# A change to a kernel

A Trainium2 kernel in raw Bass. Each change is traced through the code before it is run; then its result is given, and at the end why.

## The inputs

From the reference program:

~~~python
D_MODEL = 2048
BATCH = 1
SEQ = 256
DEPTH = 2
CHUNK = 64
N_META = 16
ROPE_THETA = 500000.0
NORM_EPS = 1e-5
N_A_LAYERS = DEPTH // 2
N_B_LAYERS = DEPTH - N_A_LAYERS
A_HEADS = 8
A_HEAD_DIM = D_MODEL // (2 * A_HEADS)
A_ROT = A_HEAD_DIM // 4
A_QBLOCK = 128
B_HEAD_DIM = 64
B_Q_HEADS = D_MODEL // B_HEAD_DIM
B_KV_HEADS = 4
B_GROUP = B_Q_HEADS // B_KV_HEADS
B_ROT = B_HEAD_DIM // 4
WINDOW = 128
WINDOW_CHUNKS = WINDOW // CHUNK
DEPTH_2 = 1
Q_BLOCK = 128
SB_HEAD_DIM = 128
SB_WIDTH = D_MODEL // 4
SB_HEADS = SB_WIDTH // SB_HEAD_DIM
FOX_HEAD_DIM = 128
FOX_WIDTH = D_MODEL // 4
FOX_HEADS = FOX_WIDTH // FOX_HEAD_DIM
RWKV_HEAD_DIM = 64
RWKV_WIDTH = D_MODEL // 2
RWKV_HEADS = RWKV_WIDTH // RWKV_HEAD_DIM
DECAY_LORA = 64
AAA_LORA = 64
GATE_LORA = 160
RWKV_IN = 3 * RWKV_WIDTH + DECAY_LORA + AAA_LORA + GATE_LORA
N_BRANCHES = 3
N_IN = 3 * SB_WIDTH + 3 * FOX_WIDTH + FOX_HEADS + RWKV_IN + N_BRANCHES * D_MODEL
D_FF = 4 * D_MODEL
RMS_EPS = 1e-6
def setup_inputs(seed=0):
    out = dict(first_inputs(seed))
    for name, value in second_inputs(seed + 1).items():
        if name != "x":
            out[name + "_2"] = value
    return out
def setup_inputs(seed=0):
    import zlib
    import numpy as np
    out = dict(_drawn_inputs(seed))
    spreads = {}
    factors = {'a_lambda_k2': 3.162,
     'a_subln': 4.431,
     'kv_norm': 8.0,
     'b_norm': 8.0,
     'b_sinks': 8.0,
     'rwkv_k_k_2': 51.884,
     'rwkv_ln_w_2': 2.737,
     'rwkv_ln_b_2': 25.241}
    for name, (base, spread) in spreads.items():
        noise = np.random.default_rng([zlib.crc32(name.encode()), seed]).standard_normal(out[name].shape)
        drawn = base * np.exp(spread * noise) if base else spread * noise
        out[name] = jnp.asarray(drawn.astype(out[name].dtype))
    for name, factor in factors.items():
        out[name] = (out[name] * factor).astype(out[name].dtype)
    return out
~~~

## The kernel

This version passes the check below. Parts that the changes do not touch are left out, as marked.

~~~python
from contextlib import ExitStack
import concourse.bass as bass
import numpy as np
from concourse import mybir
ALU = mybir.AluOpType
ACT = mybir.ActivationFunctionType
F32 = mybir.dt.float32
F32R = mybir.dt.float32r
AX = mybir.AxisListType
D = 2048
SEQ = 256
META = 16
NT = SEQ + META
KT = D // 128
CHUNK = 64
TILE = 16 * 128
NEG = -1e30
HEADS_A = 8
# ... lines 19 to 29 left out
TILES = [("a", 8 * HEADS_A), ("a_out", 16), ("kv", 4), ("b", 8 * GROUPS_B), ("b_out", 16), ("zz", 33),
         ("rounds", 64), ("gates", 10), ("bc", 8), ("mix_out", 16), ("mlp", 2 * FF_TILES)]
FIRST = {}
for _name, _n in TILES:
    FIRST[_name] = sum(n for _, n in TILES[:len(FIRST)])
N_TILES = sum(n for _, n in TILES)
# ... lines 36 to 46 left out
C_AT, C_N = columns([("ident", 128), ("ones", 128), ("hones", 128), ("tri", 128), ("after", 128),
# ... lines 48 to 77 left out
def build(nc, w, x, params, consts, lora, out, spill):
    with ExitStack() as ctx:
# ... lines 80 to 89 left out
        og = sb("og", [128, KT, NT])
# ... lines 91 to 101 left out
        ps = ctx.enter_context(nc.psum_tensor("ps", [128, 8, 512], F32))
        def c(name, rows=128):
            a, b = C_AT[name]
            return C[0:rows, a:b]
# ... lines 106 to 122 left out
        x_in, cp_in, out_in = sem("x_in"), sem("cp_in"), sem("out_in")
        x_spilled, x_back = sem("x_spilled"), sem("x_back")
        eps_set = sem("eps_set")
        def phase(name, **steps):
            return {e: Steps(sem(f"{name}_{e}"), s.split()) for e, s in steps.items()}
        def done(phase_name, t, i=0, per=0):
            return FIRST[phase_name] + t + 1 + per * i
        def round_weights(act, phase_name, t, i=0, per=0):
            m = FIRST[phase_name] + t
            if m >= N_TILES:
                return
            act.wait_ge(raw_in[m % 2], 32 * (m // 2 + 1) + 16 * per * i)
            if m >= 2:
                act.wait_ge(tile_done, m - 1 + per * i)
            nc.scalar.activation(wh[:, m % 2, :, :].rearrange("p a b -> p (a b)"),
                                 raw[:, 2 * (m % 2):2 * (m % 2) + 2, :, :].rearrange("p a b c -> p (a b c)"),
                                 ACT.Copy)\
                .then_inc(hi_done, 1)
        def tile(pe, phase_name, t, i, per, parts, n, m=128, ready=None, late=()):
            q = FIRST[phase_name] + t
            slot = q % 2
            pe.wait_ge(hi_done, q + 1 + per * i)
            for acc, rh, rl, kts in parts:
                for kt in kts:
                    if ready is not None and kt % ready.size == 0:
                        pe.wait_ge(ready.V.sem, ready.V.at(f"l{kt // ready.size}"))
                    if kt == 12:
                        for steps, count in late:
                            pe.wait_ge(steps.sem, count)
                    nc.tensor.matmul(acc[0:m, 0:n], wh[:, slot, kt, 0:m], rh[:, kt, 0:n],
                                     start=(kt == kts[0]), stop=False)
                    nc.tensor.matmul(acc[0:m, 0:n], wh[:, slot, kt, 0:m], rl[:, kt, 0:n],
                                     start=False, stop=False)
            for acc, rh, rl, kts in parts:
                for kt in kts:
                    if kt % 8 == 0:
                        pe.wait_ge(lo_done, 2 * q + kt // 8 + 1 + 2 * per * i)
                    ins = nc.tensor.matmul(acc[0:m, 0:n], wl[:, slot, kt, 0:m], rh[:, kt, 0:n],
                                           start=False, stop=(kt == kts[-1]))
            return ins
        ALL = range(KT)
        def opening(pe, phase_name, acc, rh, rl, n, split, t=0):
            q = FIRST[phase_name] + t
            pe.wait_ge(hi_done, q + 1)
# ... lines 167 to 172 stand in the diff
                for kt in kts:
                    if kt % 8 == 0:
                        pe.wait_ge(lo_done, 2 * q + kt // 8 + 1)
                    ins = nc.tensor.matmul(acc[:, 0:n], wl[:, q % 2, kt, :], rh[:, kt, 0:n], start=False,
                                           stop=(kt == 15))
            return ins
        def opening_two(pe, phase_name, accs, rh, rl, n, split):
            for kts in (range(12), range(12, KT)):
                for t, acc in enumerate(accs):
                    q = FIRST[phase_name] + t
                    pe.wait_ge(hi_done, q + 1)
                    for kt in kts:
                        if t == 0 and kt % split.size == 0:
                            pe.wait_ge(split.V.sem, split.V.at(f"l{kt // split.size}"))
                        nc.tensor.matmul(acc[:, 0:n], wh[:, q % 2, kt, :], rh[:, kt, 0:n], start=(kt == 0), stop=False)
                        nc.tensor.matmul(acc[:, 0:n], wh[:, q % 2, kt, :], rl[:, kt, 0:n], start=False, stop=False)
                    for kt in kts:
                        if kt % 8 == 0:
                            pe.wait_ge(lo_done, 2 * q + kt // 8 + 1)
                        ins = nc.tensor.matmul(acc[:, 0:n], wl[:, q % 2, kt, :], rh[:, kt, 0:n], start=False,
                                               stop=(kt == 15))
                    if kts[-1] == KT - 1:
                        ins.then_inc(tile_done, 1)
        def part(pe, phase_name, t, k, acc, rh, rl, n):
            q = FIRST[phase_name] + t
            slot = q % 2
            if k == 0:
                pe.wait_ge(hi_done, q + 1)
            if k < 4:
                for kt in range(4 * k, 4 * k + 4):
                    nc.tensor.matmul(acc[:, 0:n], wh[:, slot, kt, :], rh[:, kt, 0:n], start=(kt == 0), stop=False)
                    ins = nc.tensor.matmul(acc[:, 0:n], wh[:, slot, kt, :], rl[:, kt, 0:n], start=False, stop=False)
            else:
                pe.wait_ge(lo_done, 2 * q + k - 3)
                for kt in range(8 * (k - 4), 8 * (k - 4) + 8):
                    ins = nc.tensor.matmul(acc[:, 0:n], wl[:, slot, kt, :], rh[:, kt, 0:n], start=False,
                                           stop=(kt == 15))
            return ins
        def first(i, t, split):
# ... lines 212 to 217 stand in the diff
                self.src, self.pair, self.n = src, pair, n
                s = phase(name, a="h0 h1 h2 h3", v="l0 l1 l2 l3")
                self.A, self.V = s["a"], s["v"]
            def act(self, eng, V, written):
                for k in range(4):
                    f = slice(4 * k, 4 * k + 4)
                    eng.wait_ge(V.sem, V.at(written[k]) if isinstance(written[k], str) else written[k])
                    nc.scalar.activation(self.pair[0][:, f, 0:self.n], self.src[:, f, 0:self.n], ACT.Copy)\
                        .then_inc(self.A.sem, self.A.step(f"h{k}"))
            def quarter_act(self, eng, V, count, k):
                f = slice(4 * k, 4 * k + 4)
                eng.wait_ge(V.sem, count)
                nc.scalar.activation(self.pair[0][:, f, 0:self.n], self.src[:, f, 0:self.n], ACT.Copy)\
                    .then_inc(self.A.sem, self.A.step(f"h{k}"))
            def quarter_dve(self, eng, k):
                self.dve(eng, range(k, k + 1))
            def dve(self, eng, quarters=range(4)):
                for k in quarters:
                    f = slice(4 * k, 4 * k + 4)
                    eng.wait_ge(self.A.sem, self.A.at(f"h{k}"))
                    nc.vector.tensor_tensor(self.pair[1][:, f, 0:self.n], self.src[:, f, 0:self.n],
                                            self.pair[0][:, f, 0:self.n].bitcast(F32), ALU.subtract)\
                        .then_inc(self.V.sem, self.V.step(f"l{k}"))
        class Norm:
            def __init__(self, name, src, n, eps_col, outs, residual=None, written=None, after=None):
                self.written, self.after = written, after
                self.src, self.n, self.eps_col, self.outs, self.residual = src, n, eps_col, outs, residual
                s = phase(name, a="sq0 sq1 sq2 sq3 root", t="s0 s1 s2 s3",
                          v="var rstd " + " ".join(
                              f"o{k}_{kt}" + (f" r{kt - 4}" if residual is not None and kt >= 4 else "")
                              for k in range(len(outs)) for kt in range(KT))
                          + (" r12 r13 r14 r15" if residual is not None else ""))
                self.A, self.T, self.V = s["a"], s["t"], s["v"]
                a = carve([("low", ARENA - 9 * NT), ("sq", 2, 4 * NT), ("rstd", NT)])
                self.rstd = a["rstd"][:, 0:n]
                self.sq = [a["sq"][:, k, :].rearrange("p (a b) -> p a b", a=4)[:, :, 0:n] for k in range(2)]
                self.last = f"r{KT - 1}" if residual is not None else f"o{len(outs) - 1}_{KT - 1}"
            def act(self, eng):
                for k in range(4):
# ... lines 257 to 262 left out
                    nc.scalar.activation(self.sq[k % 2], self.src[:, 4 * k:4 * k + 4, 0:self.n],
# ... lines 264 to 268 left out
                for k, (gain, dst, split) in enumerate(self.outs):
                    if split is not None:
                        split.act(eng, self.V, [f"o{k}_{4 * j + 3}" for j in range(4)])
# ... lines 272 to 279 left out
            def dve(self, eng):
# ... lines 281 to 294 left out
                for k, (gain, dst, split) in enumerate(self.outs):
                    if k:
                        eng.wait_ge(self.outs[k - 1][2].V.sem, self.outs[k - 1][2].V.at("l3"))
                    for kt in range(KT):
                        nc.vector.scalar_tensor_tensor(
                            out=dst[:, kt, 0:n], in0=self.src[:, kt, 0:n], scalar=p(gain, kt), in1=self.rstd,
                            op0=ALU.mult, op1=ALU.mult)\
                            .then_inc(V.sem, V.step(f"o{k}_{kt}"))
                        if self.residual is not None and kt >= 4:
                            residual(kt - 4)
                        if split is not None and kt % 4 == 3 and kt > 3:
                            eng.wait_ge(V.sem, V.at(f"o{k}_{kt - 4}"))
                            split.dve(eng, range(kt // 4 - 1, kt // 4))
                    if split is not None:
                        eng.wait_ge(V.sem, V.at(f"o{k}_{KT - 1}"))
# ... lines 310 to 347 left out
        class Factor:
# ... lines 349 to 379 left out
            def pe_all(self, eng):
                eng.wait_ge(self.V.sem, self.V.at("col"))
                for b, (cols, m) in enumerate(self.blocks):
                    ins = mm(self.out[:, cols], self.col[0:m, b:b + 1].to_broadcast([m, 128]),
                             c("ident", m)[:, 0:m])
                ins.then_inc(self.T.sem, self.T.step("all"))
        class TwoNorms:
# ... lines 387 to 397 left out
            def act(self, eng, kt):
# ... lines 399 to 406 left out
                nc.scalar.activation(og[:, kt, 0:n], x, ACT.Copy, scale=self.both[:, kt:kt + 1])\
                    .then_inc(A.sem, A.step(f"y{kt}"))
                eng.wait_ge(A.sem, A.at(f"y{kt}"))
                nc.scalar.activation(uh[:, kt, 0:n], og[:, kt, 0:n], ACT.Copy)\
                    .then_inc(A.sem, A.step(f"h{kt}"))
            def dve(self, eng, kt):
# ... lines 413 to 421 left out
                nc.vector.tensor_tensor(ul[:, kt, 0:n], og[:, kt, 0:n], uh[:, kt, 0:n].bitcast(F32), ALU.subtract)\
# ... lines 423 to 448 left out
            def pe_all(self, eng):
                eng.wait_ge(self.V.sem, self.V.at("col"))
                for k in range(4):
                    ins = mm(self.running[:, 128 * k:128 * k + 128], self.col[:, k:k + 1].to_broadcast([128, 128]),
                             c("ident"))
# ... lines 454 to 460 left out
            def dve_pair(self, eng):
# ... lines 462 to 467 left out
                def norm(k):
                    if k >= 2:
                        eng.wait_ge(V.sem, V.at(f"l_{k - 2}"))
                    nc.vector.tensor_tensor(self.normed(k), og[:, 4 * k:4 * k + 4, 0:n],
# ... lines 472 to 558 left out
        split_a = Split("split_a", og, (hh, hl), NT)
        norm_a = Norm("norm_a", xT, NT, 0, [("a", og, split_a)], after="a")
# ... lines 561 to 600 left out
        def attn_a_pe(pe):
# ... lines 602 to 604 left out
            lower, upper = slice(0, 64), slice(64, 128)
            for i in range(HEADS_A):
                for t in range(7):
                    acc = ps[:, t % 2, :]
                    if t >= 2 or i:
                        pe.wait_ge(A.sem, A.at(freed[t], i if t >= 2 else i - 1))
                    if t or not i:
                        if t == 6:
                            attn_a_scores(pe, i, lower, upper)
                        tile(pe, "a", 8 * i + t, 0, 0, [(acc, hh, hl, ALL)], NT,
                             ready=first(i, t, split_a)).then_inc(tile_done, 1)
                    else:
                        for piece in range(6):
                            if piece == 2:
                                attn_a_sum(pe, i - 1)
                            ins = part(pe, "a", 8 * i, piece, acc, hh, hl, NT)
                        ins.then_inc(tile_done, 1)
                pe.wait_ge(A.sem, A.at("v1", i))
                for piece in range(4):
                    part(pe, "a", 8 * i + 7, piece, ps[:, 1, :], hh, hl, NT)
                pe.wait_ge(V.sem, V.at("wm", i))
                nc.tensor.transpose(ps[:, 2, 0:128], p0[:, 0, META:144], c("ident"))
                nc.tensor.transpose(ps[:, 2, 128:256], p1[:, 0, META:144], c("ident"))
                nc.tensor.transpose(ps[:, 2, 256:384], p1[:, 0, 144:NT], c("ident"))
                nc.tensor.transpose(ps[0:META, 3, 0:128], p0[:, 0, 0:META], c("ident"))
                nc.tensor.transpose(ps[0:META, 3, 128:256], p1[:, 0, 0:META], c("ident"))
                nc.tensor.transpose(ps[0:META, 3, 256:NT], pm[0:META, 0, :], c("ident", META)[:, 0:META])\
                    .then_inc(T.sem, T.step("wt"))
                for piece in (4, 5):
                    ins = part(pe, "a", 8 * i + 7, piece, ps[:, 1, :], hh, hl, NT)
                ins.then_inc(tile_done, 1)
                pe.wait_ge(A.sem, A.at("wT", i))
                pe.wait_ge(V.sem, V.at("wTm", i))
                for d in range(2):
                    o = ps[:, 6 + d, :]
                    f = slice(128 * d, 128 * d + 128)
                    mm(o[:, 0:NT], v[0:META, 2, f], fa["wTm"][0:META, :], stop=False)
                    mm(o[:, 0:256], v[:, 0, f], fa["wT"][:, 0:256], start=False, stop=False)
# ... lines 643 to 649 stand in the diff
            pe.wait_ge(V.sem, V.at("qadd", i))
            for a in range(2):
                o = ps[:, 4 + a, :]
                def scores(rows, query, keys, at):
                    return nc.tensor.matmul(o[rows, at + keys.start:at + keys.stop], q[:, a, query], k[:, a, keys],
                                            start=True, stop=True, skip_group_check=True)
                scores(slice(0, 128), slice(0, 128), slice(0, 80), 0)
                scores(slice(0, 128), slice(128, 256), slice(0, 208), BLOCK1)
                scores(upper, upper, slice(80, 144), 0)
                scores(upper, slice(192, 256), slice(208, NT), BLOCK1)
                ins = scores(slice(0, META), slice(256, NT), slice(0, META), META_Q)
            ins\
                .then_inc(T.sem, T.step("scores"))
            pe.wait_ge(A.sem, A.at("v1", i))
            if i:
                pe.wait_ge(V.sem, V.at("var", i - 1))
            for tok in range(2):
                for d in range(2):
                    nc.tensor.transpose(ps[:, 2, 256 * tok + 128 * d:256 * tok + 128 * d + 128],
                                        fa["vT"][:, d, 128 * tok:128 * tok + 128], c("ident"))
            for d in range(2):
                ins = nc.tensor.transpose(ps[0:META, 3, 128 * d:128 * d + 128], fa["vT"][:, d, 256:NT], c("ident"))
            ins\
                .then_inc(T.sem, T.step("vt"))
        def attn_a_act(act):
            A, T, V = SA["a"], SA["t"], SA["v"]
            for i in range(HEADS_A):
                ends = i == HEADS_A - 1
                for t in range(2):
                    act.wait_ge(tile_done, done("a", 8 * i + t))
                    if i:
                        act.wait_ge(T.sem, T.at("scores", i - 1))
                    nc.scalar.activation(fa["k"][:, t, 0:META], ps[:, t, 256:NT], ACT.Copy)
                    nc.scalar.activation(fa["k"][:, t, META:NT], ps[:, t, 0:256], ACT.Copy)\
                        .then_inc(A.sem, A.step(f"k{t}"))
                    round_weights(act, "a", 8 * i + t + 2)
                for t in range(2):
                    act.wait_ge(tile_done, done("a", 8 * i + 2 + t))
# ... lines 688 to 722 left out
                if ends:
                    split_ao.quarter_act(act, V, V.at("og1", 1), 0)
                    act.wait_ge(eps_set, 6)
# ... lines 726 to 731 left out
                if ends:
# ... lines 733 to 737 left out
            round_weights(act, "a_out", 1)
            split_ao.quarter_act(act, V, V.at("og1", HEADS_A - 1), 3)
        def attn_a_dve(dve):
# ... lines 741 to 762 left out
            for i in range(HEADS_A):
                ends = i == HEADS_A - 1
# ... lines 765 to 803 left out
                if ends:
# ... lines 805 to 811 left out
                if ends:
# ... lines 813 to 816 left out
                if ends:
# ... lines 818 to 825 left out
                for d in range(2):
                    dve.wait_ge(V.sem, V.at(f"o{d}", i))
                    nc.vector.scalar_tensor_tensor(
                        out=og[:, 2 * i + d, :], in0=fa["o"][:, d, :], scalar=1.0 - LAMBDA_INIT,
                        in1=fa["ga"][:, d, :], op0=ALU.mult, op1=ALU.mult)\
                        .then_inc(V.sem, V.step(f"og{d}"))
            split_ao.quarter_dve(dve, 3)
        split_ao = Split("split_ao", og, (hh, hl), NT)
        a_out = Product("a_out", "a_out", (hh, hl), NT, xT, add=True, split=split_ao, after="kv")
        early_kv = Early("early_kv", "kv", (kh, kl), NT, a_out.blocks(),
# ... lines 836 to 838 left out
        split_b = Split("split_b", og, (hh, hl), SEQ)
        split_bo = Split("split_bo", og, (gh, gl), SEQ)
        SK = phase("kv", a="c0 c1 k10 m10 k11 m11", t="vt",
                   v="rs cosr sinr shuf rsin rcos radd k00 m00 k01 m01 v2 v3 neg0 neg1 neg2 neg3 neg4 v table")
        STEPS_B = 4 * GROUPS_B
# ... lines 844 to 871 left out
        def kv_act(act):
            A, V = SK["a"], SK["v"]
            def gain(k):
                for kt in range(4 * k, 4 * k + 4):
                    ins = nc.scalar.activation(og[:, kt, 0:SEQ], xT[:, kt, 0:SEQ], ACT.Copy, scale=p("b", kt))
# ... lines 877 to 910 left out
            nc.vector.stream_shuffle(sh, x, swap)\
                .then_inc(V.sem, V.step("shuf"))
            dve.wait_ge(V.sem, V.at("shuf"))
            nc.vector.tensor_tensor(sh, sh, both(f2["sinr"]), ALU.mult)\
                .then_inc(V.sem, V.step("rsin"))
            nc.vector.tensor_tensor(x, x, both(f2["cosr"]), ALU.mult)\
                .then_inc(V.sem, V.step("rcos"))
            dve.wait_ge(V.sem, V.at("rcos"))
            nc.vector.tensor_tensor(x, x, sh, ALU.add)\
                .then_inc(V.sem, V.step("radd"))
            dve.wait_ge(V.sem, V.at("radd"))
            for e in range(2):
                kd_copy(nc.vector.tensor_copy, V, 0, e)
            split_b.quarter_dve(dve, 2)
            split_b.quarter_dve(dve, 3)
            for k in (2, 3):
                dve.wait_ge(tile_done, done("kv", k))
                nc.vector.tensor_tensor(f2["kv"][:, k, :], ps[:, k, 0:NT], f2["rs"], ALU.mult)\
                    .then_inc(V.sem, V.step(f"v{k}"))
            dve.wait_ge(V.sem, V.at("v3"))
            for k, (rows, at) in enumerate((((0, 128), (0, 48)), ((0, 128), (192, 240)), ((0, 64), (128, 192)),
                                          ((0, 64), (448, 512)), ((64, 128), (256, 320)))):
                nc.vector.memset(ps[rows[0]:rows[1], 2:4, at[0]:at[1]], NEG)\
                    .then_inc(V.sem, V.step(f"neg{k}"))
        def turn_kv(pe):
            pe.wait_ge(SK["v"].sem, SK["v"].at("v3"))
            kv = f2["kv"]
            for b in range(5):
                keys = slice(64 * b - 64, 64 * b) if b else slice(NT - 64, NT)
                for k in range(2):
                    for a in range(2):
                        at = 256 * (b % 2) + 128 * k
                        ins = mm(ps[64 * a:64 * a + 64, 4 + b // 2, at:at + 128], kv[:, 2 + k, keys], c("ident"))
            ins\
                .then_inc(SK["t"].sem, SK["t"].step("vt"))
        def attn_b_pe(pe):
            A, T, V = SB["a"], SB["t"], SB["v"]
            q, kd, v2, p0, p1 = f2["q"], f2["kd"], f2["v2"], f2["p0"], f2["p1"]
# ... lines 949 to 954 stand in the diff
            turn_kv(pe)
            pe.wait_ge(SK["a"].sem, SK["a"].at("m11"))
            for s in range(STEPS_B):
                g, ends = s // 4, s == STEPS_B - 1
                pe.wait_ge(SQ["v"].sem, SQ["v"].at("radd", s))
                if s:
                    pe.wait_ge(A.sem, A.at("e3", s - 1))
                halves = [(slice(64 * a, 64 * a + 64), 2 + a) for a in range(2)]
                for rows, at, keys, to in ((slice(0, 64), 0, slice(0, 80), 48), (slice(64, 128), 64, slice(0, 144), 48),
                                           (slice(0, 64), 128, slice(0, 208), 240),
                                           (slice(64, 128), 192, slice(0, 16), 240),
                                           (slice(64, 128), 192, slice(80, 272), 240)):
                    for r_, b in halves:
                        ins = quad(ps[rows, b, to + keys.start:to + keys.stop], q[r_, s % 2, at:at + 64],
                                   kd[r_, g, keys])
                ins\
                    .then_inc(T.sem, T.step("sc"))
                if not ends:
                    pe.wait_ge(SQ["a"].sem, SQ["a"].at("q", s))
                    tile(pe, "b", 1 + 2 * s, 0, 0, [(ps[:, 0, :], hh, hl, ALL)], SEQ).then_inc(tile_done, 1)
                if s:
                    pe.wait_ge(V.sem, V.at("gate", s - 1))
# ... lines 977 to 982 stand in the diff
                                               c("ident"))
                for b, o in ((1, 0), (2, 256)):
                    turn(ps[:, 6, o:o + 128], p0, b)
                    turn(ps[:, 6, o + 128:o + 256], p1, b)
                for b in (3, 4):
                    turn(ps[:, 7, 128 * b - 384:128 * b - 256], p1, b)
                turn(ps[:, 7, 256:384], p0, 0)
                turn(ps[:, 7, 384:512], p1, 0)\
                    .then_inc(T.sem, T.step("wt"))
                for k in (4, 5):
                    ins = part(pe, "b", n, k, ps[:, 1, :], hh, hl, SEQ)
                ins\
                    .then_inc(tile_done, 1)
                if not s:
                    pe.wait_ge(SK["v"].sem, SK["v"].at("table"))
                pe.wait_ge(A.sem, A.at("wx", s))
                pe.wait_ge(V.sem, V.at("w2", s))
                if s >= 2:
                    pe.wait_ge(V.sem, V.at("o", s - 2))
                o = ps[:, 4 + s % 2, 0:256]
                for b, cols, w_ in ((0, slice(0, 256), w2[:, 256:512]), (1, slice(0, 256), wx[:, 0:256]),
                                    (2, slice(0, 256), wx[:, 256:512]), (3, slice(128, 256), w2[:, 0:128]),
                                    (4, slice(128, 256), w2[:, 128:256])):
                    for a in range(2):
                        r_ = slice(64 * a, 64 * a + 64)
                        ins = quad(o[r_, cols], v2[r_, b, 64 * g:64 * g + 64], w_[r_, :], start=(b == 0),
                                   stop=(b == 4))
                ins\
                    .then_inc(T.sem, T.step("pv"))
        def attn_b_act(act):
            A, T, V = SB["a"], SB["t"], SB["v"]
            stb = f2["stb"]
            def query(s):
                n = 0 if s == 0 else 2 * s - 1
                act.wait_ge(tile_done, done("b", n))
                nc.scalar.activation(f2["q"][:, s % 2, :], ps[:, 0, 0:256], ACT.Copy)\
                    .then_inc(SQ["a"].sem, SQ["a"].step("q"))
                round_weights(act, "b", n + 2)
            query(0)
            for s in range(STEPS_B):
                ends = s == STEPS_B - 1
# ... lines 1024 to 1035 left out
                if not ends:
# ... lines 1037 to 1042 left out
                n = 2 + 2 * s - ends
# ... lines 1044 to 1049 left out
        def attn_b_dve(dve):
# ... lines 1051 to 1076 left out
            for s in range(STEPS_B):
# ... lines 1078 to 1118 left out
                nc.vector.tensor_tensor(og[:, s, 0:256], ps[:, 4 + s % 2, 0:256], f2["gb"][:, s % 2, :], ALU.mult)\
# ... lines 1120 to 1138 left out
        tmp = {n: og[:, 2 * k:2 * k + 2, 0:256] for k, n in enumerate("r k v kk".split())}
# ... lines 1140 to 1152 left out
        def zz_pe(pe):
# ... lines 1154 to 1178 left out
            def turn_v(zv, step):
                for h in H4:
                    for tok in range(2):
                        bank, at = 4 + h // 2, 256 * (h % 2) + 128 * tok
                        ins = nc.tensor.transpose(ps[:, bank, at:at + 128], zv[:, h, 128 * tok:128 * tok + 128],
                                                  c("ident"))
# ... lines 1185 to 1204 left out
            for h in H4:
# ... lines 1206 to 1209 left out
                mm(o[:, 0:128], c("ident"), c("not_after"), start=False)
                mm(o[:, 256:384], zk_a[:, h, 128:256], zq_a[:, h, 128:256], stop=False)
                mm(o[:, 256:384], c("tri"), L[:, h, 256:384], start=False, stop=False)
                ins = mm(o[:, 256:384], c("ident"), c("not_after"), start=False)
# ... lines 1214 to 1222 left out
            for h in H4:
# ... lines 1224 to 1228 left out
                mm(o[:, 0:128], c("ident"), c("future"), start=False)
# ... lines 1230 to 1233 left out
                ins = mm(o[:, 256:384], c("ident"), c("future"), start=False)
# ... lines 1235 to 1241 left out
            for h in H4:
                nc.tensor.transpose(ps[:, h, 0:128], pr[:, h, 0:128], c("ident"))
                nc.tensor.transpose(ps[:, h, 128:256], pr[:, h, 128:256], c("ident"))
                ins = nc.tensor.transpose(ps[:, h, 256:384], pr[:, h, 256:384], c("ident"))
# ... lines 1246 to 1354 left out
        def zz_dve(dve):
# ... lines 1356 to 1358 left out
            old = og[:, 0, 0:256]
# ... lines 1360 to 1476 left out
        def bank(t):
# ... lines 1478 to 1492 left out
        def fill(pe, i, parts):
            for part in parts:
# ... lines 1495 to 1525 left out
                acc = ps[:, bank(t), 0:SEQ]
# ... lines 1527 to 1550 left out
        def gate_out(act, i, t):
            act.wait_ge(tile_done, FIRST["rounds"] + 16 * i + t + 1)
            acc = ps[:, bank(t), 0:SEQ]
# ... lines 1554 to 1583 left out
        def land(dve, i, t):
# ... lines 1585 to 1589 left out
            nc.vector.scalar_tensor_tensor(out=o, in0=ps[:, bank(t), 0:255],
# ... lines 1591 to 1602 left out
        def rwkv_pe(pe):
# ... lines 1604 to 1629 left out
            for i in range(ROUNDS):
# ... lines 1631 to 1652 left out
                for at, src in ((0, bx), (256, cx)):
                    for b, p_, k, r_, h_ in cells:
                        quad(ps[h_, p_, at + 64 * b:at + 64 * b + 64], src[r_, k, :], id64[r_, :])
# ... lines 1656 to 1741 left out
        def rwkv_act(act):
            A, T, V, HA, HT, HV = SW["a"], SW["t"], SW["v"], SH["a"], SH["t"], SH["v"]
            flat = "p a b -> p (a b)"
            def decays(i):
# ... lines 1746 to 1753 left out
                ends = tmp["ec"][:, :, CHUNK - 1:SEQ:CHUNK]
                act.wait_ge(A.sem, A.at("enc", i))
                nc.scalar.activation(ends, ends, ACT.Exp, scale=-DECAY)\
# ... lines 1757 to 1829 left out
            nc.scalar.activation(yh[:, 0:6, :], og[:, 8:14, 0:256], ACT.Copy)\
                .then_inc(SY["a"].sem, SY["a"].step("h0"))
            act.wait_ge(V.sem, V.at("gy", ROUNDS - 1))
            nc.scalar.activation(yh[:, 6:8, :], og[:, 14:16, 0:256], ACT.Copy)\
                .then_inc(SY["a"].sem, SY["a"].step("h1"))
        def rwkv_dve(dve):
# ... lines 1836 to 1867 left out
            for i in range(ROUNDS):
# ... lines 1869 to 2012 left out
                nc.vector.tensor_tensor(og[:, 8 + 2 * i:10 + 2 * i, 0:256], pair(5), g, ALU.mult)\
                    .then_inc(V.sem, V.step("gy"))
            dve.wait_ge(SY["a"].sem, SY["a"].at("h0"))
            nc.vector.tensor_tensor(yl[:, 0:6, :], og[:, 8:14, 0:256], yh[:, 0:6, :].bitcast(F32), ALU.subtract)\
                .then_inc(SY["v"].sem, SY["v"].step("l0"))
            dve.wait_ge(SY["a"].sem, SY["a"].at("h1"))
            nc.vector.tensor_tensor(yl[:, 6:8, :], og[:, 14:16, 0:256], yh[:, 6:8, :].bitcast(F32), ALU.subtract)\
                .then_inc(SY["v"].sem, SY["v"].step("l1"))
            merge(dve, ROUNDS - 1, SMB, 2, "g15")
        class Pairs(Split):
            size = 2
            def __init__(self, name, src, pair, n):
                self.src, self.pair, self.n = src, pair, n
# ... lines 2026 to 2077 left out
        def bc_dve(dve):
# ... lines 2079 to 2085 left out
            for t in range(8):
                at, f = (2, 6)[t % 2], slice(2 * t, 2 * t + 2)
                dve.wait_ge(tile_done, done("bc", t))
                nc.vector.tensor_tensor(og[:, f, 0:256], ps[:, at:at + 2, 0:256], gc[:, f, :], ALU.mult)\
                    .then_inc(SM.sem, SM.step(f"m{t}"))
                dve.wait_ge(SM.sem, SM.at(f"m{t}"))
                nc.vector.tensor_tensor(xT[:, f, 0:SEQ], xT[:, f, 0:SEQ], og[:, f, 0:256], ALU.add)\
# ... lines 2093 to 2096 left out
        PIECES = ((range(0, 2), 2), (range(2, 4), 3), (range(4, 8), 4), (range(8, 12), 2), (range(12, 16), 4))
        XG_AT = {t: (2 * t - 6, 2 * t - 5) for t in range(3, 11)}
        SX = phase("mix", a=" ".join(f"q{t} m{t}" + "".join(f" x{j}" for j in XG_AT.get(t, ())) for t in range(KT))
                            + " root n0 n1 n2 n3 n4",
                   v="both g0 " + " ".join(f"s{t} g{t}" for t in range(1, KT))
                     + " var col t0 u0 t1 u1 l0 t2 u2 l1 t3 u3 l2 t4 u4 l3 l4",
                   t="sum all")
        SN2 = phase("hidden_norm", a="s0 s1 s2 s3", t="sum",
                    v="p0 h0 p1 h1 p2 h2 p3 h3 r1 r2 r3 f1 f2 mean square")
        SO = phase("out_norm", a=" ".join(f"q{t} v{t}" for t in range(KT)) + " root", t="sum all",
                   v=" ".join(f"s{t}" for t in range(1, KT)) + " var col p0 o0 p1 o1 p2 o2 p3 o3")
        fx = carve([("pair", PAIR), ("r", 4, 256), ("sq", 4, 256), ("mg", KT, 256), ("xg", KT, 256), ("sum", 256),
                    ("both", KT), ("col", 2), ("mean", 2), ("square", 2)])
        run, squares = fx["mg"][:, 0:4, :], (fx["mg"][:, 4:8, :], fx["mg"][:, 8:12, :])
        sums = ps[:, 6, 0:4].rearrange("p (a b) -> p a b", b=2)[:, :, 0]
        factor = ps[:, 7, 0:SEQ]
        def over_tokens(n):
            return factor.unsqueeze(1).to_broadcast([128, n, SEQ])
        def four(b):
            return ps[:, b:b + 2, :].rearrange("p a (b n) -> p (a b) n", b=2)
        def piece(k):
            kts, b = PIECES[k]
            n = len(kts)
            dst = four(b) if n == 4 else ps[:, b, :].rearrange("p (b n) -> p b n", b=2)
            return slice(kts[0], kts[-1] + 1), n, dst
        def column_sums(pe, src, steps):
            for b in range(2):
                ins = mm(ps[:, 6, 2 * b:2 * b + 2], src[:, 128 * b:128 * b + 128], c("ones")[:, 0:2])
            ins.then_inc(steps.sem, steps.step("sum"))
        def spread_column(pe, col, steps):
            for b in range(2):
                ins = mm(factor[:, 128 * b:128 * b + 128], col[:, b:b + 1].to_broadcast([128, 128]), c("ident"))
            ins.then_inc(steps.sem, steps.step("all"))
        def mix_pe(pe):
            A, T, V = SX["a"], SX["t"], SX["v"]
            opening_two(pe, "mix_out", (ps[:, 0, :], ps[:, 1, :]), hh, hl, SEQ, split_m)
            for t in range(2, KT):
                if t >= 4:
# ... lines 2135 to 2143 stand in the diff
            def high(k):
                pe.wait_ge(A.sem, A.at(f"n{k}"))
                for t in range(2):
                    q = first_ + t
                    pe.wait_ge(hi_done, q + 1)
                    for kt in PIECES[k][0]:
                        nc.tensor.matmul(ps[:, t, 0:SEQ], wh[:, q % 2, kt, :], hh[:, kt, 0:SEQ], start=(kt == 0),
                                         stop=False)
                    pe.wait_ge(lo_done, 2 * q + PIECES[k][0][0] // 8 + 1)
                    for kt in PIECES[k][0]:
                        nc.tensor.matmul(ps[:, t, 0:SEQ], wl[:, q % 2, kt, :], hh[:, kt, 0:SEQ], start=False,
                                         stop=False)
            def low(k):
                pe.wait_ge(V.sem, V.at(f"l{k}"))
                for t in range(2):
                    q = first_ + t
                    for kt in PIECES[k][0]:
                        ins = nc.tensor.matmul(ps[:, t, 0:SEQ], wh[:, q % 2, kt, :], hl[:, kt, 0:SEQ], start=False,
                                               stop=(kt == KT - 1))
                    if k == len(PIECES) - 1:
                        ins.then_inc(tile_done, 1)
            pe.wait_ge(V.sem, V.at("g13"))
            high(0)
            for k in range(1, len(PIECES)):
# ... lines 2168 to 2173 stand in the diff
                acc = ps[:, t % 4, 0:SEQ]
                act.wait_ge(tile_done, done("mix_out", t))
                if t < KT - 1:
                    round_weights(act, "mix_out", t + 2)
                if t >= 3:
                    act.wait_ge(V.sem, V.at(f"s{t - 2}"))
                nc.scalar.activation(ps[:, 5 + t % 2, 0:SEQ] if t else fx["sum"], acc, ACT.Square)\
                    .then_inc(A.sem, A.step(f"q{t}"))
                if t == 0:
                    act.wait_ge(V.sem, V.at("both"))
                nc.scalar.activation(fx["mg"][:, t, :], acc, ACT.Copy, scale=fx["both"][:, t:t + 1])\
                    .then_inc(A.sem, A.step(f"m{t}"))
                for j in XG_AT.get(t, ()):
                    if j == 0:
                        act.wait_ge(x_back, 16)
                    nc.scalar.activation(fx["xg"][:, j, :], xT[:, j, 0:SEQ], ACT.Copy, scale=p("mlp_pre", j))\
                        .then_inc(A.sem, A.step(f"x{j}"))
            act.wait_ge(V.sem, V.at("var"))
            nc.scalar.activation(fx["col"], fx["col"], ACT.Sqrt)\
                .then_inc(A.sem, A.step("root"))
            round_weights(act, "mlp", 1)
            for k in range(len(PIECES)):
                f, n, u_ = piece(k)
                act.wait_ge(V.sem, V.at(f"u{k}"))
                nc.scalar.activation(hh[:, f, 0:SEQ], u_, ACT.Copy)\
                    .then_inc(A.sem, A.step(f"n{k}"))
        def mix_dve(dve):
            A, T, V = SX["a"], SX["t"], SX["v"]
            a, b = (P_AT[g][0] for g in ("mix_post", "mlp_pre"))
            nc.vector.tensor_tensor(fx["both"], P[:, a:a + KT], P[:, b:b + KT], ALU.mult)\
                .then_inc(V.sem, V.step("both"))
            for t in range(KT):
                if t:
                    dve.wait_ge(A.sem, A.at(f"q{t}"))
                    if t > 1:
                        dve.wait_ge(V.sem, V.at(f"s{t - 1}"))
                    nc.vector.tensor_tensor(fx["sum"], fx["sum"], ps[:, 5 + t % 2, 0:SEQ], ALU.add)\
                        .then_inc(V.sem, V.step(f"s{t}"))
                dve.wait_ge(A.sem, A.at(f"m{t}"))
                nc.vector.tensor_scalar(og[:, t, 0:SEQ], ps[:, t % 4, 0:SEQ], p("mix_post", t), None, ALU.mult)\
# ... lines 2214 to 2270 left out
        def mlp_act(act):
            A, V = SU["a"], SU["v"]
            def output(t):
# ... lines 2274 to 2277 left out
                nc.scalar.activation(ps[:, 5 + t % 2, 0:SEQ] if t else fx["sum"], og[:, t, 0:SEQ], ACT.Square)\
                    .then_inc(Q.sem, Q.step(f"q{t}"))
                nc.scalar.activation(fx["mg"][:, t, :], og[:, t, 0:SEQ], ACT.Copy, scale=p("mlp_post", t))\
# ... lines 2281 to 2316 left out
        def mlp_dve(dve):
            A, V = SU["a"], SU["v"]
            Q, N = SN2["a"], SN2["v"]
            def hidden(t):
                if 2 <= t < 6:
# ... lines 2322 to 2328 left out
                    nc.vector.tensor_tensor(four(4), og[:, f, 0:SEQ], over_tokens(4), ALU.mult)\
# ... lines 2330 to 2362 left out
            def body(i):
# ... lines 2364 to 2375 left out
                for t in range(16):
                    dve.wait_ge(tile_done, done("mlp", 16 + t, i, 32))
                    if ran(i - 1):
                        nc.vector.tensor_tensor(og[:, t, 0:256], ps[:, t % 4, 0:256], og[:, t, 0:256], ALU.add)\
                            .then_inc(V.sem, V.step(f"d{t}"))
                    else:
                        nc.vector.tensor_copy(og[:, t, 0:256], ps[:, t % 4, 0:256])\
# ... lines 2383 to 2410 left out
        def _(sp):
            sp.dma_start(xT[:, :, :], x).then_inc(x_in, 16)
            sp.dma_start(C[:, :], consts).then_inc(cp_in, 16)
            sp.dma_start(P[:, :], params).then_inc(cp_in, 16)
            for s in range(4):
                sp.dma_start(raw[:, s, :, :].rearrange("p a b -> p (a b)"), w[:, s, :])\
                    .then_inc(raw_in[s // 2], 16)
            def load(n, slot):
                sp.dma_start(raw[:, slot, :, :].rearrange("p a b -> p (a b)").unsqueeze(1),
                             w[:, bass.ds(n, 1), :]).then_inc(raw_in[slot // 2], 16)
            with sp.Fori(1, N_TILES // 2) as i:
                for s in range(4):
                    sp.wait_ge(lo_done, 4 * i + s - 3)
                    load(4 * i + s, s)
            for s in range(2 * (N_TILES % 2)):
                sp.wait_ge(lo_done, 4 * (N_TILES // 2) + s - 3)
                load(4 * (N_TILES // 2) + s, s)
            for k in range(4):
                f = slice(4 * k, 4 * k + 4)
                sp.wait_ge(SO["v"].sem, SO["v"].at(f"o{k}"))
                sp.dma_start(out[:, f, :], xT[:, f, 0:SEQ]).then_inc(out_in, 16)
            sp.wait_ge(out_in, 64)
        @block.scalar
        def _(act):
            lam_act(act)
            act.wait_ge(x_in, 16)
            norm_a.act(act)
            attn_a_act(act)
            a_out.act(act, early_kv)
            kv_act(act)
            attn_b_act(act)
            b_out.act(act, two)
            zz_act(act)
            rwkv_act(act)
            bc_act(act)
            mix_act(act)
            mlp_act(act)
        @block.vector
        def _(dve):
            for k, value in enumerate((1e-5, 1e-6, 64e-5, 1.0)):
# ... lines 2451 to 2457 stand in the diff
            attn_a_dve(dve)
            a_out.dve_early(dve, early_kv)
            kv_dve(dve)
            attn_b_dve(dve)
            two.dve_gain(dve)
            b_out.dve_early(dve, two)
            two.dve_col(dve)
            two.dve_pair(dve)
            zz_dve(dve)
            rwkv_dve(dve)
            bc_dve(dve)
            mix_dve(dve)
# ... lines 2470 to 2478 stand in the diff
            attn_b_pe(pe)
            b_out.pe(pe)
            zz_pe(pe)
            rwkv_pe(pe)
            bc_pe(pe)
            mix_pe(pe)
            mlp_pe(pe)
        @block.gpsimd
        def _(pool):
            def rest(i, s):
                if s % 2 == 0:
                    pool.wait_ge(hi_done, 2 * i + s // 2 + 1)
                h = slice(8 * (s % 2), 8 * (s % 2) + 8)
                nc.gpsimd.tensor_tensor(wl[:, s // 2, h, :], raw[:, s, :, :],
                                        wh[:, s // 2, h, :].bitcast(F32), ALU.subtract)\
                    .then_inc(lo_done, 1)
            with pool.Fori(0, N_TILES // 2) as i:
                for s in range(4):
                    rest(i, s)
            for s in range(2 * (N_TILES % 2)):
                rest(N_TILES // 2, s)
def constants():
    q = np.arange(128)
    same = (q[:, None] // 64) == (q[None, :] // 64)
    col, row = q[None, :], q[:, None]
    t = {
        "ident": np.eye(128), "ones": np.ones((128, 128)), "hones": same, "tri": row >= col,
        "after": col > row, "not_after": np.where(col <= row, NEG, 0), "future": np.where(col > row, NEG, 0),
    }
    own, half = row % 64, col[:, 0:64]
    t["id64"], t["strict"], t["incl"] = own == half, own < half, own <= half
    for b in LEVELS:
        t[f"lev{b}"] = (own // (2 * b) == half // (2 * b)) & ((own // b) % 2 == 0) & ((half // b) % 2 == 1)
    t["lev1t"] = (own // 2 == half // 2) & (own % 2 == 1) & (half % 2 == 0)
    t["reset"] = np.broadcast_to(np.arange(512) % 64 != 0, (128, 512))
    pos = np.concatenate([np.arange(SEQ) + META, np.arange(META)]).astype(np.float32)
    for name, dim in (("a", 32), ("b", 16)):
        inv = np.float32(ROPE_THETA) ** (-np.arange(0, dim, 2, dtype=np.float32) / np.float32(dim))
# ... lines 2517 to 2646 left out
~~~

## The check

Each version is built for the chip and then run in the instruction-level simulator with its race detector on. The run must end, and the outputs must be finite and agree with the reference within bounds. A version can fail by a data race, a semaphore race, a deadlock, NaN or inf, wrong values, a read of memory that it has not written, or a refusal by the build. The simulator fills memory that was never written with NaN and refuses most reads of bytes that still belong to an earlier tile. The race detector takes semaphore waits and drains, with what follows from them, as order. Queue order serves between TensorE's matmuls and transposes, except in the row-tile case below; on another engine it does not order a compute instruction's write after an earlier compute instruction's read, whatever the distance. It also counts as data races, when nothing orders them, two engines on one PSUM bank and 32-partition quadrant, reads included; two matmuls from different row tiles of one tiling mode into one bank and quadrant; and two Pool instructions in which different Q7 cores both read or both write the same 16 partitions, the cores being counted from each operand's start partition. A wait on an engine's compute instruction covers its earlier compute instructions. Most reads of SBUF or PSUM bytes last written under another tensor's name are refused, padding included.

## Change 1, to the kernel above

~~~diff
--- before.py
+++ after.py
@@ -167,6 +167,8 @@
             for kts in (range(12), range(12, KT)):
                 for kt in kts:
                     if kt % split.size == 0:
+                        if kt and phase_name == "a_out":
+                            spin(4, c("ident"), 6)
                         pe.wait_ge(split.V.sem, split.V.at(f"l{kt // split.size}"))
                     nc.tensor.matmul(acc[:, 0:n], wh[:, q % 2, kt, :], rh[:, kt, 0:n], start=(kt == 0), stop=False)
                     nc.tensor.matmul(acc[:, 0:n], wh[:, q % 2, kt, :], rl[:, kt, 0:n], start=False, stop=False)
@@ -212,6 +214,9 @@
             return split if isinstance(i, int) and i == 0 and t == 0 else None
         def mm(o, lhsT, rhs, start=True, stop=True):
             return nc.tensor.matmul(o, lhsT, rhs, start=start, stop=stop)
+        def spin(bank, src, n):
+            for _ in range(n):
+                nc.tensor.matmul(ps[:, bank, 0:128], src, src, start=True, stop=True)
         class Split:
             size = 4
             def __init__(self, name, src, pair, n):
@@ -643,7 +648,9 @@
                     ins = mm(o[:, 128:256], v[:, 1, f], fa["wT"][:, 256:384], start=False)
                 ins\
                     .then_inc(T.sem, T.step("pv"))
+            spin(4, c("ident"), 4)
             attn_a_sum(pe, HEADS_A - 1)
+            spin(4, c("ident"), 4)
         def attn_a_scores(pe, i, lower, upper):
             A, T, V = SA["a"], SA["t"], SA["v"]
             k, q = fa["k"], fa["q"]
@@ -949,6 +956,7 @@
             wx, w2 = f2["wx"], f2["w2"]
             def quad(o, lhsT, rhs, start=True, stop=True):
                 return nc.tensor.matmul(o, lhsT, rhs, start=start, stop=stop, skip_group_check=True)
+            spin(4, c("ident"), 30)
             pe.wait_ge(split_b.V.sem, split_b.V.at("l3"))
             pe.wait_ge(SK["a"].sem, SK["a"].at("c0"))
             tile(pe, "b", 0, 0, 0, [(ps[:, 0, :], hh, hl, ALL)], SEQ).then_inc(tile_done, 1)
@@ -977,6 +985,8 @@
                 n = 2 + 2 * s - ends
                 for k in range(4):
                     part(pe, "b", n, k, ps[:, 1, :], hh, hl, SEQ)
+                if ends:
+                    spin(0, c("ident"), 18)
                 pe.wait_ge(V.sem, V.at("p3", s))
                 def turn(o, w_, blk):
                     return nc.tensor.transpose(o, w_[:, 2 * blk:2 * blk + 2, :].rearrange("p a k -> p (a k)"),
@@ -2135,9 +2145,12 @@
                     pe.wait_ge(V.sem, V.at(f"g{t - 4}"))
                 tile(pe, "mix_out", t, 0, 0, [(ps[:, t % 4, :], hh, hl, ALL)], SEQ).then_inc(tile_done, 1)
             pe.wait_ge(V.sem, V.at(f"s{KT - 1}"))
+            spin(5, c("ident"), 3)
             column_sums(pe, fx["sum"], T)
+            spin(5, c("ident"), 3)
             pe.wait_ge(V.sem, V.at("col"))
             spread_column(pe, fx["col"], T)
+            spin(5, c("ident"), 8)
         def mlp_opening(pe):
             A, V = SX["a"], SX["v"]
             first_ = FIRST["mlp"]
@@ -2168,6 +2181,7 @@
                 high(k)
                 low(k - 1)
             low(len(PIECES) - 1)
+            spin(5, c("ident"), 8)
         def mix_act(act):
             A, T, V = SX["a"], SX["t"], SX["v"]
             for t in range(KT):
@@ -2451,7 +2465,8 @@
                 nc.vector.memset(eps[:, k:k + 1], value).then_inc(eps_set, 1)
             nc.vector.memset(st[:, :], 1.0).then_inc(eps_set, 1)
             nc.vector.memset(eps[:, 4:6], 1.0 / D).then_inc(eps_set, 1)
-            dve.wait_ge(eps_set, 6)
+            nc.vector.memset(og[:, 0, 0:128], 1.0).then_inc(eps_set, 1)
+            dve.wait_ge(eps_set, 7)
             dve.wait_ge(cp_in, 32)
             lam_dve(dve)
             norm_a.dve(dve)
@@ -2470,9 +2485,13 @@
             mlp_dve(dve)
         @block.tensor
         def _(pe):
+            pe.wait_ge(eps_set, 7)
+            pe.wait_ge(x_in, 16)
+            spin(3, og[:, 0, 0:128], 10)
             pe.wait_ge(cp_in, 32)
             lam_pe(pe)
             norm_a.pe(pe)
+            spin(3, c("ident"), 30)
             attn_a_pe(pe)
             a_out.pe(pe)
             kv_pe(pe)
~~~

### Trace

1. The diff, hunk by hunk.
 - `opening`: for `a_out`, `spin(4, ..., 6)` before the split wait at kt 4, 8, 12; PSUM bank 4.
 - New `spin(bank, src, n)`: n fp32 matmuls into `ps[:, bank, 0:128]`, start and stop set, no increment.
 - `attn_a_pe` tail: `spin(4)` on both sides of the last `attn_a_sum`.
 - `attn_b_pe` head: `spin(4, ..., 30)`.
 - `attn_b_pe`, last s: `spin(0, ..., 18)` before the `p3` wait.
 - `mix_pe` tail: `spin(5)` three times, with counts 3, 3, 8.
 - `mlp_opening` tail: `spin(5, ..., 8)`.
 - DVE start: memset of `og[:, 0, 0:128]`, wait raised to 7.
 - PE start: waits on `eps_set` 7 and `x_in` 16, `spin(3, og, 10)`, then `spin(3, ident, 30)` after `norm_a.pe`.

2. Operands of `spin`. `src` serves as both stationary and moving operand, 128 by 128; the output is 128 fp32 columns, 512 bytes, within one 2 KiB bank. `c("ident")` is a slice of `C` already used with `mm`. PE may read SBUF and write PSUM. With start set, the Trainium skill's PSUM page says the matmul clears written bits across the whole bank on the quadrants it writes, so an open accumulation in that bank would be harmed. Each bank therefore needs its readers, its writers and its open groups checked.

3. Start. DVE: four `eps` memsets, one of `st`, one of `eps[:, 4:6]`, one of `og`: 4+1+1+1 = 7, the value awaited. PE waits for 7, so `og[:, 0, 0:128]` is written, under that name, before the first spin reads it. Does the printed `act.wait_ge(eps_set, 6)` become ambiguous? All seven increments come from DVE, and 6 still covers the first six memsets. Does DVE later overwrite `og` beneath the spin's read? `norm_a` writes `og` after `rstd`, which depends on the sums that PE makes in `norm_a.pe`, later on the same queue than the spin. MATMULs complete in program order by the TensorE page, so those sums finish after the spin. That WAR closes, given that `var` consumes the T steps as their names say. The `ident` spin into bank 3 comes after `norm_a.pe`; the banks for lam and the norm sum are in left-out lines, so nothing is claimed there.

4. Bank 4 around attention A. Scores go to `ps[:, 4 + a, :]`. Could a reader of head 7's scores in bank 4 still be running at the tail spin? Before the last `pv`, PE has waited for `wm`, `wT` and `wTm`, all computed from the softmax of those scores; this orders the readers through data flow, though their lines are left out. The `a_out` spins sit between matmuls accumulating into `acc`; the bank of that acc is in left-out Product lines. If it is not 4, the open group is safe. No finding on printed lines.

5. Bank 4 at the head of `attn_b_pe`. Kv tiles use banks 0 to 3 (`ps[:, k, 0:NT]`), and DVE's NEG memsets cover `2:4`, which is banks 2 and 3. `turn_kv` writes `4 + b // 2`, banks 4 to 6, on PE after the spin, and needs no semaphore against it. Whether the kv factor lives in bank 4 is left out. Open, but without evidence.

6. Bank 0 in the last step of attention B, s = 15. The last tile into bank 0 is issued at s = 14: `1 + 2*14 = 29`. `query(15)` reads it on ACT with n = 29 and increments `q`. At s = 15 PE first waits for `SQ["v"]` `radd`, the rotated query, which follows `q`. So bank 0's readers have finished. The accumulation open at that point is `ps[:, 1, :]`, a different bank. Quads write banks 2 and 3. Closed.

7. Bank 5 in `mix_pe`, first spin. ACT writes squares to `ps[:, 5 + t % 2, ...]`: t = 13 to bank 6, t = 14 to bank 5, t = 15 to bank 6. DVE adds t = 14 at `s14`. PE waits for `s15`, a later DVE compute instruction, and a wait on an engine's compute instruction covers its earlier compute instructions. Closed. The second spin precedes `spread_column` on PE, so the `all` increment covers it as well.

8. Bank 5, third spin, eight matmuls after `spread_column`. The increment is inside `spread_column`: `ins.then_inc(steps.sem, steps.step("all"))`, on the last spread matmul. The eight spins come afterwards and increment nothing. Who touches bank 5 next? PIECES entry 2 is `(range(4, 8), 4)`, n = 4, so `dst = four(4)`, i.e. `ps[:, 4:6, :]`: banks 4 and 5. ACT reads `u_` from there for `n2` after waiting for `u2`; DVE makes `u2` there. Question: can any wait put `u2` behind the spins?

9. PE's increments after `all`. The mix phase has only `t="sum all"`. `mlp_opening` then waits for `g13`; `high(k)` waits for `n{k}`, `hi_done`, `lo_done` and increments nothing; `low(k)` increments `tile_done` only for k = 4, after waiting for `l4`. `l4` follows `u4`, and `u4` follows `u2` in the DVE step order `t2 u2 l1 t3 u3 l2 t4 u4 l3 l4`. So the first PE increment after the spins can only come once DVE is past `u2`. A left-out DVE wait before `u2` on that `tile_done` would deadlock the passing code, so none can exist. DVE's wait for `n0` leads to ACT, whose waits, `u0` among them, are again not for PE after `all`.

10. Hence the spin writes to bank 5, all four quadrants, and DVE's `u2` write and ACT's `n2` read of bank 5 are unordered. Time may separate them, since pieces 0 and 1 come between, but the detector takes only waits and drains as order. Two engines on one bank and quadrant without order count as a race. It was not there before: formerly no PE write to bank 5 followed `all` until the opening was done.

11. Remaining: the spin after `low(4)`. It follows the `tile_done` of both opening tiles, but later mlp tiles carry their own `tile_done`, which would cover it for later users of bank 5. No second finding is needed. No wait added to PE depends on PE itself, so no deadlock appears.

12. Weighing: the eight spins after `spread_column` race with `u2` in bank 5 on every schedule, by the ordering rules. The open doubts, the banks of `a_out`, lam and kv, would mostly yield races too, with wrong values less likely. The forecast is a data race on PSUM bank 5.

Verdict before the run: it fails with a data race (chance of passing: 6 in 100).

### Result

The version failed with a data race.

~~~text
PsumBankConflict: PSUM bank conflict (core 0): DVE WRITE(ps) and the earlier PE WRITE(ps) both use PSUM bank 5, partitions 0-31, and nothing orders them: the earlier instruction is PE instruction #15415 and engine DVE is only synchronized with PE instructions through #15407.
Prior Instruction I-22532 :  PE Matmult out=[dt.float32@ps_set+2560:[[4096, 128], [1, 128]]] in=[dt.float32@C_set:[[4000, 128], [1, 128]], dt.float32@C_set:[[4000, 128], [1, 128]]] start_tensor_calc=True stop_tensor_calc=True tile_size=(128, 128) tile_position=(0, 0) 
Current Instruction I-5117 : DVE TensorTensor wait:S[mix_v]>=39 out=[dt.float32@ps_set+2048:[[4096, 128], [1, 1024]]] in=[dt.float32@arena_set+11264:[[19178, 128], [1, 1024]], dt.float32@ps_set+3584:[[4096, 128], [0, 4], [1, 256]]] op=AluOpType.mult  update:S[mix_v]++1
~~~

## Trying a fix

Step 10 found it. The `all` increment rides on PE #15407; the eight spins end at #15415, in bank 5 unordered with DVE's `u2`. Bank 0 is free after `s15`. The spins after `low(4)` likewise trail their increments; bank 2, free after `l3`, serves before it.

~~~diff
--- before.py
+++ after.py
@@ -2151,5 +2151,5 @@
             pe.wait_ge(V.sem, V.at("col"))
             spread_column(pe, fx["col"], T)
-            spin(5, c("ident"), 8)
+            spin(0, c("ident"), 8)
         def mlp_opening(pe):
             A, V = SX["a"], SX["v"]
@@ -2181,6 +2181,6 @@
                 high(k)
                 low(k - 1)
+            spin(2, c("ident"), 8)
             low(len(PIECES) - 1)
-            spin(5, c("ident"), 8)
         def mix_act(act):
             A, T, V = SX["a"], SX["t"], SX["v"]
~~~

`s15` covers `g12`, bank 0's last reader on DVE, and follows ACT's `m12`; the opening restarts bank 0 with `kt == 0`. Bank 2 is free once `n3` and `l3` are awaited, and the `tile_done` increments of `low(4)` now cover its spins. No semaphore count changes. The risk is a left-out user of bank 0 or 2, or a fault in the part of the MLP that the stopped run did not reach. Both seem small. Chance of passing: 88 in 100.

The patched version passed the check.

The run confirms the cure in the simulator; the patched version was not run on a chip. The cause's "unordered with DVE's `u2`" is true of `u2`, but the reported write waits for step 39, `l0`, so it is likely `t2`. That bank 2 is free after `l3` rests partly on left-out lines. The patch gives up spinning after `low(4)`, and no run tested that hunk alone.

## Why change 1 failed

The deciding rule, stated with the check, is that two engines on one PSUM bank and quadrant need semaphore or drain order. Before the change, PE's last instruction ahead of the opening was the spread matmul that carries `all`, and PE wrote nothing to bank 5 after it until the opening was done. The PSUM page makes a real overlap a hardware error, but pieces 0 and 1 come between, so whether a chip would overlap here is not run and unclear.

The trace in hindsight. Steps 8 to 10 decided it, by asking which PE increment could follow the eight spins before bank 5 is used again.

Step 6 is false in "Quads write banks 2 and 3": only the score quads do, since the `pv` quads write `ps[:, 4 + s % 2, 0:256]`. Its closing of bank 0 stands.

Steps 3, 4, 5, 6 and 11 leaned on left-out lines. The patched version keeps the spins at the start, in bank 4 and in the last step of attention B, so the doubts of steps 3 to 6 close for the simulator. It moves the spin after `low(4)` ahead of it and into bank 2, so step 11's claim about later users of bank 5 stays untested; no second fault was asserted.

To carry over. When filler matmuls are added after the instruction that carries the last increment, find the next increment on a PE matmul, transpose or drain (one on a trailing nop does not signal their completion) and check that every other engine's later use of that PSUM bank, in the quadrants they write, is ordered after them: by a wait on that or a later such PE increment, direct or through another engine. Check too that the fillers are ordered after the other engines' earlier uses of the bank.
